# A change to a kernel

A Trainium2 kernel in Tile. Each change is traced through the code before it is run; then its result is given, and at the end why.

## The inputs

From the reference program:

~~~python
D_MODEL = 1024
BATCH = 1
SEQ = 512
DEPTH = 2
CHUNK = 64
N_MIXERS = 2
N_LAYERS_A = (DEPTH + N_MIXERS - 1) // N_MIXERS
N_LAYERS_B = DEPTH // N_MIXERS
CONV_A_WIDTH = 31
CONV_B_WIDTH = 3
N_GROUPS = 4
EXPERTS_PER_GROUP = 8
N_EXPERTS = N_GROUPS * EXPERTS_PER_GROUP
TOP_K = 2
D_EXPERT = D_MODEL // 2
ROUTE_BLOCK = 128
ALPHA = (2.0 * DEPTH) ** 0.25
BETA = (8.0 * DEPTH) ** -0.25
LN_EPS = 1e-5
kernel_name = "hybrid_conv_hmoe_deepnorm_adaln"
_drawn_inputs = setup_inputs
def setup_inputs(seed: int = 0) -> dict:
    key = jax.random.key(seed)
    ks = jax.random.split(key, 26)
    D, F = D_MODEL, D_EXPERT
    nrm = lambda k, shape, s: jax.random.normal(k, shape, jnp.float32) * s
    return {
        "x": nrm(ks[0], (BATCH, SEQ, D), 1.0),
        "c": nrm(ks[1], (BATCH, D), 1.0),
        "ada_w": nrm(ks[2], (DEPTH, D, 6 * D), 0.5 * D ** -0.5),
        "ada_b": nrm(ks[3], (DEPTH, 6 * D), 0.01),
        "a_w_in": nrm(ks[4], (N_LAYERS_A, D, 2 * D), D ** -0.5),
        "a_b_in": nrm(ks[5], (N_LAYERS_A, 2 * D), 0.01),
        "a_w_dw": nrm(ks[6], (N_LAYERS_A, CONV_A_WIDTH, D), CONV_A_WIDTH ** -0.5),
        "a_b_dw": nrm(ks[7], (N_LAYERS_A, D), 0.01),
        "a_ln_g": 1.0 + nrm(ks[8], (N_LAYERS_A, D), 0.01),
        "a_ln_b": nrm(ks[9], (N_LAYERS_A, D), 0.01),
        "a_w_out": nrm(ks[10], (N_LAYERS_A, D, D), BETA * D ** -0.5),
        "a_b_out": nrm(ks[11], (N_LAYERS_A, D), 0.01),
        "b_w_in": nrm(ks[12], (N_LAYERS_B, D, 3 * D), D ** -0.5),
        "b_w_dw": nrm(ks[13], (N_LAYERS_B, CONV_B_WIDTH, D), CONV_B_WIDTH ** -0.5),
        "b_w_out": nrm(ks[14], (N_LAYERS_B, D, D), BETA * D ** -0.5),
        "mix_ln_g": 1.0 + nrm(ks[15], (DEPTH, D), 0.01),
        "mix_ln_b": nrm(ks[16], (DEPTH, D), 0.01),
        "ffn_ln_g": 1.0 + nrm(ks[17], (DEPTH, D), 0.01),
        "ffn_ln_b": nrm(ks[18], (DEPTH, D), 0.01),
        "r_w_group": nrm(ks[19], (DEPTH, D, N_GROUPS), D ** -0.5),
        "r_b_group": nrm(ks[20], (DEPTH, N_GROUPS), 0.01),
        "r_w_expert": nrm(ks[21], (DEPTH, D, N_EXPERTS), D ** -0.5),
        "r_b_expert": nrm(ks[22], (DEPTH, N_EXPERTS), 0.01),
        "e_w_gate": nrm(ks[23], (DEPTH, N_EXPERTS, D, F), D ** -0.5),
        "e_w_up": nrm(ks[24], (DEPTH, N_EXPERTS, D, F), D ** -0.5),
        "e_w_down": nrm(ks[25], (DEPTH, N_EXPERTS, F, D), BETA * F ** -0.5),
    }
def setup_inputs(seed=0):
    import zlib
    import numpy as np
    out = dict(_drawn_inputs(seed))
    spreads = {}
    factors = {'a_b_in': 7.358,
     'a_b_dw': 4.652,
     'a_ln_g': 5.368,
     'a_ln_b': 7.573,
     'a_b_out': 3.825,
     'mix_ln_b': 2.744,
     'ffn_ln_g': 2.949,
     'ffn_ln_b': 8.099,
     'r_b_group': 4.645,
     'r_b_expert': 6.759}
    for name, (base, spread) in spreads.items():
        noise = np.random.default_rng([zlib.crc32(name.encode()), seed]).standard_normal(out[name].shape)
        drawn = base * np.exp(spread * noise) if base else spread * noise
        out[name] = __import__('jax').numpy.asarray(drawn.astype(out[name].dtype))
    for name, factor in factors.items():
        out[name] = (out[name] * factor).astype(out[name].dtype)
    return out
~~~

## The kernel

This version passes the check below. Parts that the changes do not touch are left out, as marked.

~~~python
from collections import deque
from contextlib import ExitStack
from itertools import zip_longest
import concourse.bass as bass
import concourse.tile as tile
from concourse import mybir
from concourse._compat import with_exitstack
F32 = mybir.dt.float32
F32R = mybir.dt.float32r
BF = mybir.dt.bfloat16
I32 = mybir.dt.int32
AF = mybir.ActivationFunctionType
OP = mybir.AluOpType
AX = mybir.AxisListType
ET = mybir.EngineType
D = 1024
SEQ = 512
KD = 8
NQ = 4
DEPTH = 2
NE = 32
NG = 4
CAP = 64
TAPS = 31
ALPHA = (2.0 * DEPTH) ** 0.25
EPS = 1e-5
RING = 6
NW2 = 21
LAST = 3
BIG = 1e30
FAR = 4096.0
PASSES = ((2, 2), (1, 1, 1, 1), (4,), (2, 2), (3, 1), (2, 2), (4,), (2, 2), (2, 2), (3, 1), (4,), (2, 2), (2, 2),
          (2, 2), (4,), (1, 1, 1, 1))
NP = len(PASSES)
SLOTS = [n for p in PASSES for n in p]
FIRST = [sum(len(p) for p in PASSES[:g]) for g in range(NP)]
RANKS = [-2, -1] + [0] * (NE - 2)
for _r, _p in enumerate(sorted(range(2, NE), key=lambda p: (-SLOTS[p], p))):
    RANKS[_p] = _r
STEPS = (0, 1, 1, 1, 1, 1, 1, 0)
TAPS_PE = (0, 0, 0, 0, 0, 0, 0, 10)
TAPS_G = (12, 12, 12, 12, 12, 11, 11, 6)
@with_exitstack
def trunk_kernel(ctx: ExitStack, tc: tile.TileContext, x, c, ada_w, ada_b, a_w_in, a_b_in, a_w_dw, a_b_dw,
# ... lines 45 to 48 left out
    sb = ctx.enter_context(tc.tile_pool(name="sb", bufs=1))
    pp = ctx.enter_context(tc.tile_pool(name="pp", bufs=1, space=bass.MemoryType.PSUM))
    ctx.enter_context(tc.manual_schedule())
    V, S, G, PE = nc.vector, nc.scalar, nc.gpsimd, nc.tensor
    def T(shape, dt, tag, bufs=1):
        return sb.tile(shape, dt, name=tag, tag=tag, bufs=bufs)
    def W(shape, dt=F32):
        return sb.tile(shape, dt, name="w2", tag="w2", bufs=NW2)
    def M(shape, dt=F32):
        return sb.tile(shape, dt, name="w4", tag="w4", bufs=4)
    PB = {"a": 4, "b": 2, "c": 2}
    def P(tag, shape=(128, 512)):
        return pp.tile(list(shape), F32, name="p" + tag, tag=tag, bufs=PB[tag])
    def bc(ap, shape):
        return ap.to_broadcast(shape)
    todo, have = deque(), deque()
    state = {"out": 0}
    ids = {}
    def pump(n=RING):
        while todo and state["out"] < n:
            have.append(todo.popleft()())
            state["out"] += 1
    def unit():
        return have.popleft()
    def done(n=1):
        state["out"] -= n
        pump()
    def R(shape):
        return sb.tile(shape, F32, name="ring", tag="ring", bufs=RING)
    def u_ada(i, r, kp):
        def f():
            t = R([128, 2, 2048])
            nc.sync.dma_start(t, ada_w[i, kp * 256:(kp + 1) * 256, r * 2048:(r + 1) * 2048]
                              .rearrange("(k p) n -> p k n", p=128))
            return t
        return f
    def u_ada1(i, v, kq):
        def f():
            t = R([128, 4, D])
            w = ada_w[i, kq * 512:(kq + 1) * 512, v * D:(v + 1) * D].rearrange("(k p) n -> p k n", p=128)
            for z in (slice(0, 3), slice(3, 4)) if kq else (slice(0, 4),):
                nc.sync.dma_start(t[:, z], w[:, z])
            return t
        return f
    def u_ain(q):
        def f():
            t = R([128, KD, 2, 256])
            for h in (1, 0):
                nc.sync.dma_start(t[:, :, h, :], a_w_in[0, :, h * D + q * 256:h * D + q * 256 + 256]
                                  .rearrange("(k p) n -> p k n", p=128))
            return t
        return f
    def u_bin(nb):
        def f():
            t = R([128, 3, KD, 128])
            for z, part in enumerate((1, 2, 0)):
                nc.sync.dma_start(t[:, z], b_w_in[0, :, part * D + nb * 128:part * D + nb * 128 + 128]
                                  .rearrange("(k p) n -> p k n", p=128))
            return t
        return f
    def u_out(w, h):
        def f():
            t = R([128, 4, D])
            nc.sync.dma_start(t, w[h * 512:(h + 1) * 512, :].rearrange("(k p) n -> p k n", p=128))
            return t
        return f
    def experts(i, g):
        if g == 0:
            return [slice(0, 1), slice(1, 2)]
        if (i, g) not in ids:
            ids[i, g] = [bass.ds(nc.values_load(ids[i][:1, p:p + 1], engines=[ET.SP], min_val=0, max_val=NE - 1), 1)
                         for p in range(FIRST[g], FIRST[g] + len(PASSES[g]))]
        return ids[i, g]
    def u_gu(i, g, u):
        def f():
            n = 4 // len(PASSES[g])
            t = R([128, 4 // n, n, 2, 512])
            for s, e in enumerate(experts(i, g)):
                for z, w in enumerate((e_w_gate, e_w_up)):
                    nc.sync.dma_start(t[:, s, :, z, :], w[i, e, u * n * 128:(u + 1) * n * 128, :]
                                      .rearrange("o (k p) n -> p (o k) n", p=128))
            return t
        return f
    def u_dn(i, g, u):
        def f():
            n = 4 // len(PASSES[g])
            t = R([128, 4 // n, n, D])
            for s, e in enumerate(experts(i, g)):
                nc.sync.dma_start(t[:, s], e_w_down[i, e, u * n * 128:(u + 1) * n * 128, :]
                                  .rearrange("o (k p) n -> p (o k) n", p=128))
            return t
        return f
    def q_ada(i, r):
        return [u_ada(i, r, kp) for kp in range(4)]
    todo += [u_ada1(0, 1, 0), u_ada1(0, 1, 1), u_ain(0), u_ada1(0, 0, 0), u_ada1(0, 0, 1)]
    rest = deque(q_ada(0, 1) + [u_ada1(0, v, kq) for v in (4, 5) for kq in range(2)])
    for nb, n in enumerate(STEPS):
        todo += [u_ain(nb // 2)] if nb and nb % 2 == 0 else []
        todo += [rest.popleft() for _ in range(n)]
    for i in range(DEPTH):
        if i == 1:
            todo += [u_bin(nb) for nb in range(2)]
            for nb in range(2, KD):
                todo += [u_bin(nb), u_ada1(1, 1 + nb // 2, nb % 2)]
        else:
            todo += list(rest)[:-1]
        todo += [u_out((a_w_out, b_w_out)[i][0], h) for h in range(2)]
        todo += [u_ada1(1, 5, 0), u_ada1(1, 5, 1)] if i else list(rest)[-1:] + q_ada(1, 0)
        for g in range(NP):
            n = len(PASSES[g])
            todo += [u_gu(i, g, u) for u in range(2 * n)] + [u_dn(i, g, u) for u in range(n)]
    rows = [W([128, 128]) for _ in range(5)]
    RC = {}
    def prow(E, t, r, ap):
        n = ap.shape[0]
        E.dma_start(rows[t][r:r + n, :], ap)
        return r + n
    r = prow(nc.sync, 0, 0, c.rearrange("o (r p) -> (o r) p", p=128))
    prow(nc.sync, 0, r, ada_b.rearrange("l (r p) -> (l r) p", p=128))
    X = T([128, NQ, D], F32, "X")
    nc.sync.dma_start(X, x[0].rearrange("(q p) d -> p q d", p=128))
    pump(1)
    r = 0
    for name, ap in (("b_in", a_b_in), ("b_dw", a_b_dw), ("ln_g", a_ln_g), ("ln_b", a_ln_b), ("b_out", a_b_out),
                     ("mg", mix_ln_g), ("mb", mix_ln_b), ("fg", ffn_ln_g), ("fb", ffn_ln_b)):
        RC[name] = r
        r = prow(nc.sync, 1, r, ap.rearrange("l (r p) -> (l r) p", p=128))
        if name == "b_out":
            pump(2)
    n1 = r
    prow(nc.sync, 2, 0, a_w_dw[0, :16].rearrange("k (r p) -> (k r) p", p=128))
    prow(nc.sync, 3, 0, a_w_dw[0, 16:].rearrange("k (r p) -> (k r) p", p=128))
    prow(nc.sync, 4, 0, b_w_dw[0].rearrange("k (r p) -> (k r) p", p=128))
    pump()
    def half(q, h):
        return X[:, q, h * 512:(h + 1) * 512]
    def load_router(i):
        t = W([128, KD, NG + NE])
        S.dma_start(t[:, :, :NG], r_w_group[i].rearrange("(k p) n -> p k n", p=128))
        S.dma_start(t[:, :, NG:], r_w_expert[i].rearrange("(k p) n -> p k n", p=128))
        return t
    def fold_router(i, rw, aff, off):
        p = P("c")
        for k in range(KD):
            PE.matmul(p[:, :NG + NE], bc(off[:, k:k + 1], [128, 128]), rw[:, k, :], start=k == 0, stop=k == KD - 1)
        V.tensor_add(rb[:, i, :], rb[:, i, :], p[:, :NG + NE])
        V.tensor_mul(rw, rw, bc(aff[:, :, None], [128, KD, NG + NE]))
    IOTA = dict(allow_small_or_imprecise_dtypes=True)
    jp = W([128, 128], I32)
    G.iota(jp, pattern=[[1, 128]], base=0, channel_multiplier=-1)
    ident = T([128, 128], F32, "ident")
    V.tensor_scalar(ident, jp, 0.0, None, op0=OP.is_equal)
    before = T([128, 128], BF, "before")
    V.tensor_scalar(before, jp, 0.0, None, op0=OP.is_gt)
    ones_b = T([128, 128], BF, "ones_b")
    V.memset(ones_b, 1.0)
    mw = W([128, 128])
    V.memset(mw, 1.0 / D)
    ones = T([128, 32], F32, "ones")
    V.memset(ones, 1.0)
    few = T([128, 6], F32, "few")
    epst, warm, shb = few[:, 0:1], few[:, 1:2], few[:, 2:6]
    V.memset(epst, EPS)
    U = T([128, KD * SEQ], F32, "RC")
    ut = [U[:, (nb % 4) * 544:(nb % 4) * 544 + TAPS - 1 + SEQ] for nb in range(KD)]
    for nb in range(4):
        G.memset(ut[nb][:, :TAPS - 1], 0.0)
    slot = T([128, 128], F32, "slot")
    G.iota(slot, pattern=[[1, 128]], base=0, channel_multiplier=0, **IOTA)
    rev = T([128, NE], F32, "rev")
    G.iota(rev, pattern=[[-1, NE]], base=NE, channel_multiplier=0, **IOTA)
    lim = T([1, 8], F32, "lim")
    G.iota(lim, pattern=[[CAP, 8]], base=0, channel_multiplier=0, **IOTA)
    ecol = T([NE, 4], F32, "ecol")
    G.iota(ecol[:, 0:1], pattern=[[0, 1]], base=0, channel_multiplier=1, **IOTA)
    V.tensor_scalar(ecol[:, 1:2], ecol[:, 0:1], -1.0, float(NE), op0=OP.mult, op1=OP.add)
    V.tensor_scalar(ecol[:, 2:3], ecol[:, 0:1], 2.0, None, op0=OP.is_ge)
    V.tensor_scalar(ecol[:, 3:4], ecol[:, 0:1], 2.0, 0.0, op0=OP.subtract, op1=OP.min)
    rank = T([NE, NE], BF, "rank")
    cap = T([1, NE], BF, "cap")
    for p in range(NE):
        G.memset(rank[:, p:p + 1], float(RANKS[p]))
        G.memset(cap[:, p:p + 1], 32.0 * SLOTS[p])
    side = {}
    for kind in set(PASSES):
        if len(kind) > 1:
            t = side[kind] = T([128, len(kind)], F32, "side%d" % (len(side),))
            V.memset(t, 0.0)
            o = 0
            for s, n in enumerate(kind):
                for _ in range(n):
                    V.memset(t[o:o + 32, s:s + 1], 1.0)
                    o += 32
    rb = T([128, DEPTH, NG + NE], F32, "rb")
    for i in range(DEPTH):
        G.dma_start(rb[:, i, :NG], bc(r_b_group[i:i + 1, :], [128, NG]))
        G.dma_start(rb[:, i, NG:], bc(r_b_expert[i:i + 1, :], [128, NE]))
    colA = T([128, 104], F32, "colA")
    colP = T([128, n1], F32, "colP")
    dwc = W([128, TAPS * 8])
    dwb = T([128, 24], F32, "dwb")
    def columns(t, n, dst):
        p = P("b")
        PE.transpose(p[:, :n], rows[t][:n, :], ident[:n, :n])
        V.tensor_copy(dst, p[:, :n])
    def pcol(name, j, n=1):
        return colP[:, RC[name] + j:RC[name] + j + n]
    columns(0, 104, colA)
    cact = T([128, KD], F32, "cact")
    S.activation(cact, colA[:, :KD], AF.Silu)
    cw = W([128, KD, 32])
    V.tensor_copy(cw, bc(cact[:, :, None], [128, KD, 32]))
    mods = [T([128, 48], F32, f"mods{i}") for i in range(DEPTH)]
    class Ada:
        def __init__(self, i, v, tag, n=2):
            self.i, self.v, self.n, self.tag, self.k, self.p = i, v, n, tag, 0, None
        def step(self, n=1):
            for _ in range(n):
                if self.p is None:
                    self.p = P(self.tag, (128, 256 * self.n))
                w = unit()
                c = 256 * self.n
                for kk in range(4 // self.n):
                    for j in range(4):
                        PE.matmul(self.p[32 * j:32 * j + 32, :], cw[:, self.k, :], w[:, kk, j * c:(j + 1) * c],
                                  start=self.k == 0, stop=self.k == KD - 1)
                    self.k += 1
                done()
            return self
        def copy(self):
            self.s = W([128, 256 * self.n])
            S.activation(self.s, self.p, AF.Copy)
            return self
        def finish(self):
            i, s, n = self.i, self.s, 2 * self.n
            q = P(self.tag, (128, 256 * self.n))
            for b in range(n):
                PE.transpose(q[:, b * 128:(b + 1) * 128], s[:, b * 128:(b + 1) * 128], ident)
            o = self.v * 8
            z = slice(o, o + 4 * n)
            V.tensor_add(mods[i][:, z].rearrange("p (j b) -> p b j", b=n),
                         q.rearrange("p (b j r) -> p b j r", b=n, r=32)[:, :, :, 0],
                         colA[:, 8 + i * 48:][:, z].rearrange("p (j b) -> p b j", b=n))
            for v in (1, 2, 4, 5):
                if self.v <= v < self.v + self.n:
                    V.tensor_scalar(mod(i, v), mod(i, v), 1.0, None, op0=OP.add)
    class AdaV(Ada):
        def __init__(self, i, v, tag, acc):
            super().__init__(i, v, tag, 1)
            self.acc = acc
        def step(self):
            w = unit()
            for kk in range(4):
                for h in range(2):
                    src, a = w[:, kk, h * 512:(h + 1) * 512], self.acc[h]
                    if self.k == 0:
                        V.tensor_scalar(a, src, cact[:, :1], None, op0=OP.mult)
                    else:
                        V.scalar_tensor_tensor(a, src, cact[:, self.k:self.k + 1], a, op0=OP.mult, op1=OP.add)
                self.k += 1
            done()
            return self
        def copy(self):
            self.p = P(self.tag, (128, 256))
            for j in range(4):
                PE.matmul(self.p[32 * j:32 * j + 32, :], ones, self.acc[j // 2][:, j % 2 * 256:j % 2 * 256 + 256],
                          start=True, stop=True)
            return super().copy()
    def mod(i, v):
        return mods[i][:, v * 8:v * 8 + 8]
    def affine(g, b, sc, sh):
        a = T([128, KD], F32, "affA", 2)
        o = T([128, KD], F32, "affB", 2)
        V.tensor_mul(a, g, sc)
        V.tensor_mul(o, b, sc)
        V.tensor_add(o, o, sh)
        return a, o
    def row(cols, scale=1.0, tag="b"):
        res = []
        for h in range(2):
            p = P(tag)
            for b in range(4):
                PE.transpose(p[:, b * 128:(b + 1) * 128], bc(cols[:, h * 4 + b:h * 4 + b + 1], [128, 128]), ident)
            res.append(W([128, 512]))
            S.activation(res[h], p, AF.Copy, scale=scale)
        return res
    def split(hi, lo, x, E=None):
        S.activation(hi, x, AF.Copy)
        (E or V).tensor_sub(lo, x, hi.bitcast(F32))
    def mm3(p, ah, al, bh, bl, start, stop):
        PE.matmul(p, ah, bh, start=start, stop=False)
        PE.matmul(p, ah, bl, start=False, stop=False)
        PE.matmul(p, al, bh, start=False, stop=stop)
    def spread(halves, then=None, between=None):
        st = T([128, 2, 6], F32, "bst", 2)
        for h in range(2):
            V.bn_stats(st[:, h, :], halves[h])
            if between and not h:
                between()
        mv = T([128, 4], F32, "mv", 2)
        V.bn_aggr(mv[:, 0:2], st)
        if then:
            then()
        S.activation(mv[:, 2:3], mv[:, 1:2], AF.Sqrt, bias=epst, scale=1.0)
        return mv
    def invert(mv):
        V.reciprocal(mv[:, 2:3], mv[:, 2:3])
        V.tensor_scalar(mv[:, 3:4], mv[:, 0:1], mv[:, 2:3], -1.0, op0=OP.mult, op1=OP.mult)
    def ln(q, then=None):
        mv = spread([half(q, 0), half(q, 1)], then)
        invert(mv)
        for h in range(2):
            if h:
                V.tensor_scalar(half(q, h), half(q, h), mv[:, 2:3], mv[:, 3:4], op0=OP.mult, op1=OP.add)
            else:
                S.activation(half(q, h), half(q, h), AF.Identity, bias=mv[:, 3:4], scale=mv[:, 2:3])
    def to_channels(q, a, o):
        res = []
        for h in range(2):
            p = P("c", (128, 4, 128))
            t = W([128, 4, 128])
            for b in range(4):
                k = h * 4 + b
                PE.transpose(p[:, b, :], X[:, q, k * 128:(k + 1) * 128], ident)
            for b in range(4):
                k = h * 4 + b
                if h == 0:
                    S.activation(t[:, b, :], p[:, b, :], AF.Identity, bias=o[:, k:k + 1], scale=a[:, k:k + 1])
                else:
                    V.tensor_scalar(t[:, b, :], p[:, b, :], a[:, k:k + 1], o[:, k:k + 1], op0=OP.mult, op1=OP.add)
            res.append(t)
        return res
    def scale_rows(q, a, o):
        for h in range(2):
            G.tensor_mul(half(q, h), half(q, h), a[h])
            G.tensor_add(half(q, h), half(q, h), o[h])
    class Out:
        def __init__(self, grow):
            self.w, self.grow, self.ws, self.u, self.ready = [unit(), unit()], grow, {}, {}, -1
        def fold(self, k):
            self.ws[k] = []
            for h in range(2):
                z = self.w[k // 4][:, k % 4, h * 512:(h + 1) * 512]
                G.tensor_mul(z, z, self.grow[h])
                hi = W([128, 512], F32R)
                S.activation(hi, z, AF.Copy)
                self.ws[k].append((hi, W([128, 512], F32R), z))
        def low(self, k):
            self.ready = k
            for hi, lo, z in self.ws[k]:
                V.tensor_sub(lo, z, hi.bitcast(F32))
            if k % 4 == 3:
                done()
        def early(self, k, u):
            t = W([128, 512], F32R), W([128, 512], F32R)
            split(*t, u)
            self.u[k] = t
        def run(self, uT, pre, uh, ul, extra, turn, copies, logits, choose, fill):
            def u(k):
                if k not in self.u:
                    pre(k)
                    S.activation(uh[:, k, :], uT[k // 2][:, k % 2, :], AF.Copy)
            def u_low(k):
                if k not in self.u:
                    V.tensor_sub(ul[:, k, :], uT[k // 2][:, k % 2, :], uh[:, k, :].bitcast(F32))
                    self.u[k] = uh[:, k, :], ul[:, k, :]
            def prod(k, q, halves=(0, 1)):
                qs = slice(q * 128, (q + 1) * 128)
                ukh, ukl = self.u[k]
                for h in halves:
                    mm3(acc[q, h], ukh[:, qs], ukl[:, qs], *self.ws[k][h][:2], start=k == 0, stop=k == KD - 1)
            last = range(KD - LAST, KD)
            u(0)
            u_low(0)
            if extra:
                rnd.copy().finish()
                self.low(0)
                self.fold(1)
            u(1)
            acc = {(q, h): P("bcaa"[q]) for q in range(NQ) for h in range(2)}
            for k in range(KD):
                if k + 2 < KD:
                    self.fold(k + 2)
                    u(k + 2)
                if k + 1 < KD:
                    u_low(k + 1)
                    if k + 1 > self.ready:
                        self.low(k + 1)
                if extra and k == KD - 3:
                    for q in range(NQ):
                        extra(q)
                if k < KD - LAST:
                    for q in range(NQ):
                        prod(k, q)
            for q in range(NQ):
                if q < 3:
                    for k in last:
                        prod(k, q)
                    if q == 2:
                        turn(0)
                else:
                    for h in range(2):
                        for k in last:
                            prod(k, q, (h,))
                        if h == 0:
                            turn(1)
                for h in range(2):
                    V.scalar_tensor_tensor(half(q, h), half(q, h), ALPHA, acc[q, h], op0=OP.mult, op1=OP.add)
                ln(q, (lambda: copies(q - 2)) if q >= 2 else None)
            turn(2)
            copies(2)
            logits(0)
            logits(1)
            if fill.n > 1:
                fill.step()
            turn(3)
            copies(3)
            logits(2)
            logits(3)
            choose()
            fill.step(2)
    xT = [M([128, 2, SEQ]) for _ in range(4)]
    for k in range(KD):
        p = P("a")
        for q in range(NQ):
            PE.transpose(p[:, q * 128:(q + 1) * 128], X[:, q, k * 128:(k + 1) * 128], ident)
        if k % 2:
            S.activation(xT[k // 2][:, k % 2, :], p, AF.Copy)
        else:
            V.tensor_copy(xT[k // 2][:, k % 2, :], p)
    Ada(0, 1, "b", 1).step(2).copy().finish()
    hT = T([128, KD, SEQ], F32, "RB")
    for k in range(KD):
        if k % 3 == 2:
            S.activation(hT[:, k, :], xT[k // 2][:, k % 2, :], AF.Copy, scale=mod(0, 1)[:, k:k + 1])
        else:
            V.tensor_scalar(hT[:, k, :], xT[k // 2][:, k % 2, :], mod(0, 1)[:, k:k + 1], None, op0=OP.mult)
    def columns_of_taps():
        for t, n, dst in ((1, n1, colP), (2, 128, dwc[:, :128]), (3, 120, dwc[:, 128:]), (4, 24, dwb)):
            columns(t, n, dst)
    class Shift:
        def spread(self):
            self.c = W([128, KD, 32])
            V.tensor_copy(self.c, bc(mod(0, 0)[:, :, None], [128, KD, 32]))
        def step(self, w):
            p = P("b", (128, 128))
            for k in range(KD):
                for j in range(4):
                    PE.matmul(p[32 * j:32 * j + 32, :], self.c[:, k, :], w[:, k, j // 2, j % 2 * 128:j % 2 * 128 + 128],
                              start=k == 0, stop=k == KD - 1)
            self.s = W([128, 128])
            S.activation(self.s, p, AF.Copy)
        def finish(self):
            q = P("b", (128, 128))
            PE.transpose(q, self.s, ident)
            V.tensor_add(shb.rearrange("p (h e) -> p h e", h=2), q.rearrange("p (h e r) -> p h e r", h=2, r=32)[:, :, :, 0],
                         pcol("b_in", 0, 16).rearrange("p (h e) -> p h e", h=2)[:, :, :2])
    uT = [M([128, 2, SEQ]) for _ in range(4)]
    vt = [uT[k // 2][:, k % 2, :] for k in range(KD)]
    def conv(nb):
        u = ut[nb]
        def src(j):
            return u[:, j:j + SEQ], dwc[:, j * 8 + nb:j * 8 + nb + 1]
        ne, ng = TAPS_PE[nb], TAPS_G[nb]
        vp = W([128, 512])
        for j in range(ng):
            a, wj = src(j)
            z = W([128, 512]) if j else vp
            S.activation(z, a, AF.Copy, scale=wj)
            if j:
                G.tensor_add(vp, vp, z)
        if ne:
            pe = P("a")
            for j in range(ne):
                PE.matmul(pe, diag[nb][j // 4][:, j % 4, :], src(ng + j)[0], start=j == 0, stop=j == ne - 1)
        acc = [P("b"), P("b")]
        for n, j in enumerate(range(ng + ne, TAPS)):
            a, wj = src(j)
            if n == 1 and nb >= 2:
                V.scalar_tensor_tensor(acc[n], a, wj, m0, op0=OP.mult, op1=OP.subtract)
            elif n < 2:
                V.tensor_scalar(acc[n], a, wj, 0.0 if n else pcol("b_dw", nb), op0=OP.mult, op1=OP.add)
            else:
                V.scalar_tensor_tensor(acc[n % 2], a, wj, acc[n % 2], op0=OP.mult, op1=OP.add)
        if nb == KD - 1:
            V.tensor_add(vp, vp, acc[1])
            V.tensor_add(vp, vp, pe)
            V.tensor_add(vt[nb], vp, acc[0])
        else:
            t = W([128, 512])
            V.tensor_copy(t, acc[1])
            V.tensor_add(t, t, acc[0])
            if ne:
                V.tensor_add(t, t, pe)
            G.tensor_add(vt[nb], vp, t)
    diag = {}
    def build_diag(nb):
        diag[nb] = [W([128, 4, 128]) for _ in range(0, TAPS_PE[nb], 4)]
        for j in range(TAPS_PE[nb]):
            t = TAPS_G[nb] + j
            S.activation(diag[nb][j // 4][:, j % 4, :], ident, AF.Copy, scale=dwc[:, t * 8 + nb:t * 8 + nb + 1])
    def moments(k):
        sq = W([128, 512])
        S.activation(sq, vt[k], AF.Square)
        for z, src in enumerate((vt[k], sq)):
            for q in range(NQ):
                PE.matmul(pm[32 * q:32 * q + 32, z, :], mw[:, 32 * q:32 * q + 32], src[:, q * 128:(q + 1) * 128],
                          start=k == 0 and z == 0, stop=k == KD - 1 and z == 1)
    def gate(nb):
        pg, pa = pga[nb]
        b = shb if nb < 2 else pcol("b_in", 0, 16)
        sg = W([128, 512])
        S.activation(sg, pg, AF.Sigmoid, bias=b[:, 2 + nb:3 + nb] if nb < 2 else b[:, 8 + nb:9 + nb], scale=1.0)
        V.scalar_tensor_tensor(ut[nb][:, TAPS - 1:], pa, b[:, nb:nb + 1], sg, op0=OP.add, op1=OP.mult)
# ... lines 563 to 566 left out
    for nb in range(KD):
# ... lines 568 to 571 left out
        for p, h in ((pg, 1), (pa, 0)):
# ... lines 573 to 584 left out
            if nb == 0:
                first.step()
                if not h:
                    first.copy()
                    columns_of_taps()
            if h and full:
# ... lines 591 to 597 left out
        if nb % 2 == 1:
            done()
        if nb == 2:
            p = P("c")
            PE.matmul(p, mw, vt[0], start=True, stop=True)
            m0 = W([128, 512])
            S.activation(m0, p, AF.Copy, scale=float(KD))
        if nb > 2:
            moments(nb - 3)
# ... lines 607 to 618 left out
        if rounds[0].k == KD:
            full = rounds.pop(0).copy()
        if nb == 5:
            grow = row(mod(0, 2), tag="a")
# ... lines 623 to 631 left out
    moments(KD - 2)
    rnd = rounds[0]
    moments(KD - 1)
    S.activation(warm, epst, AF.Sqrt)
# ... lines 636 to 642 left out
    V.scalar_tensor_tensor(mm[:, 3], mm[:, 1], -1.0, mm[:, 2], op0=OP.mult, op1=OP.mult)
    rnd.step()
    aff, off = affine(pcol("mg", 0, 8), pcol("mb", 0, 8), mod(0, 4), mod(0, 3))
    res = Out(grow)
    res.fold(0)
    rsb = [W([128, 512]) for _ in range(2)]
    for z in range(2):
# ... lines 650 to 654 left out
        else:
            S.activation(rsb[z], pr, AF.Copy)
    fold_router(0, rw, aff, off)
    rnd.step()
    def add_bias(q):
        for h in range(2):
            G.tensor_add(half(q, h), half(q, h), gb[h])
    def conv_norm(k):
        V.tensor_mul(vt[k], vt[k], rsb[0])
        V.tensor_add(vt[k], vt[k], rsb[1])
        S.activation(vt[k], vt[k], AF.Silu, bias=pcol("ln_b", k), scale=pcol("ln_g", k))
    pre = conv_norm
    for i in range(DEPTH):
        small = W([128, 512])
        def part(o, *shape):
            n = 1
            for d in shape:
                n *= d
            t = small[:, o:o + n]
            return t if len(shape) == 1 else t.rearrange("p (a b) -> p a b", a=shape[0])
# ... lines 675 to 677 left out
        O = T([128, NQ, NE], BF, "r_O")
# ... lines 679 to 682 left out
        def turn(q):
            hr[q] = [P("b", (128, 4, 128)) for _ in range(2)]
            for k in range(KD):
                PE.transpose(hr[q][k // 4][:, k % 4, :], X[:, q, k * 128:(k + 1) * 128], ident)
        def copies(q):
            for h in range(2):
                t = W([128, 4, 128])
                if h and q == NQ - 1:
                    V.tensor_copy(t, hr[q][h])
                else:
                    S.activation(t, hr[q][h], AF.Copy)
                hr[q][h] = t
        def logits(q):
            p = P("a")
            for k in range(KD):
                PE.matmul(p[:, :3 * (NG + NE)].rearrange("p (r n) -> p r n", r=3), hr[q][k // 4][:, k % 4, :],
                          bc(rw[:, k, None, :], [128, 3, NG + NE]), start=k == 0, stop=k == KD - 1)
            V.tensor_add(Lg[:, q, :], p[:, :NG], rb[:, i, :NG])
            V.tensor_add(Ew[:, q, :], p[:, NG:NG + NE], rb[:, i, NG:])
# ... lines 702 to 705 left out
        def first_max(dst, m, src, kk):
            sh = list(src.shape)
            V.tensor_reduce(m, src, axis=AX.X, op=OP.max)
            yield
            V.tensor_tensor(dst, src, bc(m[:, :, None], sh), op=OP.is_equal)
            yield
            V.tensor_mul(dst, dst, bc(rev[:, None, NE - sh[2]:], sh))
            yield
            V.tensor_reduce(kk, dst, axis=AX.X, op=OP.max)
            yield
            V.tensor_tensor(dst, dst, bc(kk[:, :, None], sh), op=OP.is_equal)
        def choose():
            for _ in zip_longest(first_max(e1, Fl(m1), El, Fl(kk)), first_max(go, gm, Lg, kg)):
                pass
            V.scalar_tensor_tensor(Ew, o1, -BIG, Ew, op0=OP.mult, op1=OP.add)
            for _ in first_max(e2, Fl(m2), El, Fl(kk)):
                pass
            V.tensor_add(O, o1, o2)
            V.tensor_mul(by_group(O), by_group(O), bc(go[:, :, :, None], [128, NQ, NG, NE // NG]))
        def by_group(t):
            return t.rearrange("p q (g e) -> p q g e", g=NG)
# ... lines 727 to 737 left out
        for q in range(NQ):
            for j in range(q):
                PE.matmul(pos[:, q, :NE], ones_b, O[:, j, :], start=j == 0, stop=False)
            PE.matmul(pos[:, q, :NE], before, O[:, q, :], start=q == 0, stop=True)
        flex.step(flex.n - 1).copy()
        VW = W([128, 2, NQ, NE])
        V.scalar_tensor_tensor(VW[:, 0], pos[:, :, :NE], FAR, O, op0=OP.add, op1=OP.mult)
        V.tensor_scalar(VW[:, 0], VW[:, 0], -FAR, None, op0=OP.add)
        def hits(dst, e):
            V.tensor_tensor(dst, bc(slot[:, None, :dst.shape[2]], dst.shape), bc(e[:, :, None], dst.shape),
                            op=OP.is_equal)
        def onehot(t, g, at):
            o = s = 0
            while s < len(PASSES[g]):
                n = PASSES[g].count(PASSES[g][s])
                c = 32 * PASSES[g][s]
                e = FIRST[g] + s
                sh = [128, t.shape[1], n, c]
                V.tensor_tensor(t[:, :, o:o + n * c].rearrange("p q (n c) -> p q n c", c=c),
                                bc(slot[:, None, None, :c], sh), bc(at[:, :, e:e + n, None], sh), op=OP.is_equal)
                s += n
                o += n * c
        def single(g, at, dt):
            t = W([128, NQ, 128], dt)
            onehot(t, g, at)
            return t, None
        def pair(Q, at):
            if Q == NP // 2:
                return single(NP - 1, at, F32R)
            t = [W([128, 2, 256], F32R) for _ in range(2)]
            for h in range(2):
                for j in range(2):
                    onehot(t[h][:, :, j * 128:j * 128 + 128], 2 * Q - 1 + j, at[:, 2 * h:2 * h + 2])
            return t
        def oh(Q, q, j=None):
            if ohs[Q][1] is None:
                return ohs[Q][0][:, q, :]
            r = ohs[Q][q // 2][:, q % 2, :]
            return r if j is None else r[:, j * 128:j * 128 + 128]
        def xe(Q, k, j=None):
            r = xes[Q][k // 4][:, k % 4, :]
            return r if j is None or Q % (NP // 2) == 0 else r[:, j * 128:j * 128 + 128]
# ... lines 780 to 804 left out
        V.scalar_tensor_tensor(kc[:, 1:2], cntc[:NE, :1], 2.0 * NE, ecol[:, 1:2], op0=OP.mult, op1=OP.add)
        S.activation(kc[:, 0:1], cntc[:NE, :1], AF.Copy)
        V.scalar_tensor_tensor(rk[:, 2, 2:], rk[:, 0, 2:], kc[:, 1:2], rk[:, 1, 2:], op0=OP.is_gt, op1=OP.mult,
                               accum_out=kc[:, 1:2])
# ... lines 809 to 811 left out
        def by_expert(z):
            p = P("a")
            for q in range(NQ):
                PE.transpose(p[:NE, q * 128:(q + 1) * 128], VW[:, z, q, :], ident)
            t = W([NE, 512])
            S.activation(t, p[:NE, :], AF.Copy)
            return t
        def by_place(t, tag):
            p = P("a", (128, NQ, 128))
            for q in range(NQ):
                PE.matmul(p[:, q, :NE], t[:, q * 128:(q + 1) * 128], perm, start=True, stop=True)
            d = T([128, NQ, NE], F32, tag)
            V.tensor_copy(d, p[:, :, :NE])
            return d
# ... lines 826 to 851 left out
        def counts():
            nbs = W([1, NE + 1])
            V.tensor_reduce(nbs[:, :NE], nbf[:, 1], axis=AX.X, op=OP.add)
            V.tensor_reduce(nbs[:, NE:], nbs[:, :NE], axis=AX.X, op=OP.max)
            V.tensor_copy(nbi, nbs)
        def cmat(ohq, C=None):
            p = P("c")
            for q in range(NQ):
                PE.transpose(p[:, q * 128:(q + 1) * 128], ohq(q), ident)
            if C is None:
                C = W([128, 512], F32R)
            S.activation(C, p, AF.Copy)
            return C
        def slot_weights(ohq, e, kind):
            n = len(kind)
            p = P("c")
            for q in range(NQ):
                PE.matmul(p[:, :n], ohq(q), Wd[:, q, e:e + n], start=q == 0, stop=q == NQ - 1)
            w = T([128, 5], F32, "ws", 4)
            if n == 1:
                V.tensor_copy(w[:, 4:5], p[:, :1])
            else:
                V.scalar_tensor_tensor(w[:, :n], p[:, :n], 1.0, side[kind], op0=OP.mult, op1=OP.mult,
                                       accum_out=w[:, 4:5])
            return w[:, 4:5]
        def add_out(q, d, p):
            V.tensor_add(half(q, d), half(q, d), p)
        def combine(pend, j):
            if pend is not None:
                C, ys = pend
                q, d = divmod(j, 2)
                p = P("b")
                for z in range(2):
                    PE.matmul(p, C[:, q * 128:(q + 1) * 128], ys[d][z], start=z == 0, stop=z == 1)
                add_out(q, d, p)
        def block(e, rest, eid, tiles):
# ... lines 888 to 893 left out
            for h, xt in enumerate((xa, xb)):
                p = P("c")
                for q in range(NQ):
                    for z, src in enumerate((nh, nl)):
                        PE.matmul(p.rearrange("p (k n) -> p k n", n=128), t[:, q, :],
                                  src[:, 4 * h:4 * h + 4, q * 128:(q + 1) * 128], start=q == 0 and z == 0,
                                  stop=q == NQ - 1 and z == 1)
                S.activation(xt, p, AF.Copy)
                p = P("c", (128, 4, 128))
                for b in range(4):
# ... lines 904 to 938 left out
        def blocks(j):
            return nc.values_load(nbi[:1, j:j + 1], min_val=0, max_val=SEQ // CAP)
# ... lines 941 to 955 left out
        def residual(q, tag):
            sums[q] = [P(tag), P(tag)]
            for d in range(2):
                PE.matmul(sums[q][d], ident, half(q, d), start=True, stop=False)
        pend = None
        for g, kind in enumerate(PASSES):
# ... lines 962 to 972 left out
            for k in range(KD):
# ... lines 974 to 979 left out
                if k % per == per - 1:
                    done()
                if g == 1:
                    if k == 0:
                        arow, brow = row(pcol("mg", i * 8, 8), ALPHA), row(pcol("mb", i * 8, 8), ALPHA)
                        for q in range(NQ):
                            scale_rows(q, arow, brow)
                    for item in {3: (0,), 4: (1, 2), 5: (3, 4), 6: (5, 6)}.get(k, ()):
                        combine(pend, item)
                elif k:
                    combine(pend, k - 1)
                if g == 0:
                    if k in (0, 2, 4):
                        gather(0, k + 2)
                    if k == 1:
                        flex.finish()
                    elif k == 5:
                        counts()
                        ohs.append(pair(1, Vd))
                if i == 0 and g == NP - 1 and k == 0:
                    nxt_aff = affine(pcol("fg", 0, 8), pcol("fb", 0, 8), mod(1, 1), mod(1, 0))
                if i == DEPTH - 1 and g == NP - 1 and k == 6:
                    arow, brow = row(pcol("fg", i * 8, 8)), row(pcol("fb", i * 8, 8))
                if k == 5 and g:
                    ws = slot_weights(ohq, FIRST[g], kind)
                    C = cmat(ohq)
            hid = W([128, 512])
            S.activation(hid, pgu[0], AF.Silu)
            if g == NP - 1:
                S.activation(warm, epst, AF.Sqrt)
            V.tensor_mul(hid, hid, pgu[1])
            combine(pend, 7)
            def ahead(n):
                if Q < NP // 2:
                    first = g == max(0, 2 * Q - 1)
                    if first and n == 0:
                        xes.append([M([128, 4, 256]) if Q + 1 < NP // 2 else W([128, 4, 128]) for _ in range(2)])
                    for k0 in (2 * n,) if Q == 0 else (4 * j + 2 * n,):
                        gather(Q + 1, k0)
            ahead(0)
            pt = P("b")
            for b in range(4):
                PE.transpose(pt[:, b * 128:(b + 1) * 128], hid[:, b * 128:(b + 1) * 128], ident)
            hT = W([128, 512])
            V.tensor_copy(hT, pt)
            ahead(1)
            pd = [P("a"), P("a")]
            for f in range(4):
                if f % per == 0:
                    w = unit()
                order = [(d, s) for d in range(2) for s in range(ns)]
                if g == NP - 1 and f == 3:
                    order.sort(key=lambda t: t[1])
                for d, s in order:
                    a, b = cols[s]
                    PE.matmul(pd[d][a:b, :], hT[:, f * 128 + a:f * 128 + b],
                              w[:, s, f % per, d * 512:(d + 1) * 512], start=f == 0, stop=f == 3)
                if f % per == per - 1:
                    done()
                    if g == 0:
                        if f < per:
                            GF = row(mod(i, 5))
                            t = by_expert(1)
                            ahead(2)
                            Wd = by_place(t, "Wd")
                            C = cmat(ohq)
                        else:
                            ws = slot_weights(ohq, FIRST[g], kind)
                            ahead(3)
                if g == NP - 1 and f < 2 + i:
                    residual(f, ("ba", "bca")[i][f])
            ys = [W([128, 512]) for _ in range(2)]
            for d in range(2):
                V.scalar_tensor_tensor(ys[d], pd[d], ws, GF[d], op0=OP.mult, op1=OP.mult)
            for d in range(2):
                y = W([128, 512], F32R), W([128, 512], F32R)
                split(*y, ys[d])
                ys[d] = y
            pend = (C, ys)
            if j == 1 and Q + 2 <= NP // 2:
                ohs.append(pair(Q + 2, Vd))
        if dbg is not None and stop == f"moe{i}":
            for j in range(8):
                combine(pend, j)
            nc.sync.dma_start(dbg.rearrange("(q p) d -> p q d", p=128), X)
            return
        C, ys = pend
        mvs = {}
        def total(q):
            for d in range(2):
                for z in range(2):
                    PE.matmul(sums[q][d], C[:, q * 128:(q + 1) * 128], ys[d][z], start=False, stop=z == 1)
        if i == DEPTH - 1:
            for n in range(NQ + 1):
                if n < NQ:
                    total(n)
                    if n == 2:
                        residual(3, "a")
                    mvs[n] = spread(sums[n])
                if n == 0:
                    continue
                q, mv = n - 1, mvs[n - 1]
                invert(mv)
                for h in range(2):
                    t = half(q, h)
                    if h == 0 or q == NQ - 1:
                        V.scalar_tensor_tensor(t, sums[q][h], mv[:, 0:1], arow[h], op0=OP.subtract, op1=OP.mult)
                        V.scalar_tensor_tensor(t, t, mv[:, 2:3], brow[h], op0=OP.mult, op1=OP.add)
                    else:
                        S.activation(t, sums[q][h], AF.Identity, bias=mv[:, 3:4], scale=mv[:, 2:3])
                        G.tensor_mul(t, t, arow[h])
                        G.tensor_add(t, t, brow[h])
                    nc.sync.dma_start(out[0, q * 128:(q + 1) * 128, h * 512:(h + 1) * 512], t)
            break
        aff, off = nxt_aff
        hh = T([128, KD, SEQ], F32R, "RB")
        hl = T([128, KD, SEQ], F32R, "RC")
        uT = [M([128, 2, SEQ]) for _ in range(4)]
        def channels(q):
            ch[q] = to_channels(q, aff, off)
        def parts_of(q):
            qs = slice(q * 128, (q + 1) * 128)
            for h, t in enumerate(ch[q]):
                split(hh[:, 4 * h:4 * h + 4, qs], hl[:, 4 * h:4 * h + 4, qs], t, G)
        def weights(w, parts, E=None):
            res = []
            for z, h in parts:
                s = W([128, 4, 128], F32R), W([128, 4, 128], F32R)
                split(*s, w[:, z, 4 * h:4 * h + 4, :], E)
                res.append(s)
            return res
        def products(z, qs):
            for k in range(KD):
                wh, wl = ws[2 * z + k // 4]
                mm3(pw[z][:, qs], wh[:, k % 4, :], wl[:, k % 4, :], hh[:, k, qs], hl[:, k, qs], start=k == 0,
                    stop=k == KD - 1)
        parts = [(z, h) for z in range(3) for h in range(2)]
        ch, pw, ws = {}, [], []
        w = unit()
        def normalize(q):
            mv = mvs[q]
            invert(mv)
            for h in range(2):
                S.activation(half(q, h), sums[q][h], AF.Identity, bias=mv[:, 3:4], scale=mv[:, 2:3])
        def plain(z, q):
            if z == len(pw):
                pw.append(P("a"))
            for k in range(KD):
                PE.matmul(pw[z][:, q * 128:(q + 1) * 128], w[:, z, k, :], ch[q][k // 4][:, k % 4, :], start=k == 0,
                          stop=k == KD - 1)
        total(0)
        mvs[0] = spread(sums[0])
        total(1)
        mvs[1] = spread(sums[1], None, lambda: normalize(0))
        residual(2, "a")
        total(2)
        normalize(1)
        channels(0)
        mvs[2] = spread(sums[2])
        residual(3, "b")
        total(3)
        plain(0, 0)
        channels(1)
        normalize(2)
        mvs[3] = spread(sums[3])
        parts_of(0)
        plain(1, 0)
        plain(0, 1)
        channels(2)
        normalize(3)
        parts_of(1)
        plain(2, 0)
        plain(1, 1)
        plain(2, 1)
        channels(3)
        plain(0, 2)
        plain(1, 2)
        plain(2, 2)
        parts_of(2)
        parts_of(3)
        plain(0, 3)
        plain(1, 3)
        plain(2, 3)
        done()
        for nb in range(KD):
            if nb:
                ws = nxt
                pw = [P("a") for _ in range(3)]
                for z in range(3):
                    products(z, slice(0, 512))
            if nb + 1 < KD:
                nxt = weights(unit(), parts)
                done()
            if nb > 1 and nb % 2:
                rnd.copy().finish()
            if 0 < nb < KD - 1:
                if nb % 2:
                    rnd = AdaV(1, 2 + nb // 2, "c", [W([128, 512]) for _ in range(2)])
                rnd.step()
            if nb == 1:
                arow, brow = row(pcol("fg", 0, 8), tag="b"), row(pcol("fb", 0, 8), tag="b")
                for q in range(NQ):
                    scale_rows(q, arow, brow)
            if nb == 3:
                grow = row(mod(1, 2), tag="c")
            if nb == KD - 2:
                rw = load_router(1)
            if nb == KD - 1:
                aff, off = affine(pcol("mg", 8, 8), pcol("mb", 8, 8), mod(1, 4), mod(1, 3))
                fold_router(1, rw, aff, off)
                res = Out(grow)
                for k in range(2):
                    res.fold(k)
                    res.low(k)
                    res.early(k, uT[0][:, k, :])
            sg = W([128, 512])
            S.activation(sg, pw[0], AF.Copy)
            u = W([128, SEQ])
            V.tensor_mul(u, sg, pw[1])
            t = W([128, 512])
            V.tensor_scalar(t, u, dwb[:, 16 + nb:17 + nb], None, op0=OP.mult)
            for j in (1, 2):
                V.scalar_tensor_tensor(t[:, j:], u[:, :SEQ - j], dwb[:, (2 - j) * 8 + nb:(2 - j) * 8 + nb + 1], t[:, j:],
                                       op0=OP.mult, op1=OP.add)
            V.tensor_mul(uT[nb // 2][:, nb % 2, :], t, pw[2])
        pre = lambda k: None
_INS = ['x', 'c', 'ada_w', 'ada_b', 'a_w_in', 'a_b_in', 'a_w_dw', 'a_b_dw', 'a_ln_g', 'a_ln_b', 'a_w_out', 'a_b_out',
        'b_w_in', 'b_w_dw', 'b_w_out', 'mix_ln_g', 'mix_ln_b', 'ffn_ln_g', 'ffn_ln_b', 'r_w_group', 'r_b_group',
        'r_w_expert', 'r_b_expert', 'e_w_gate', 'e_w_up', 'e_w_down']
_OUTS = [((1, 512, 1024), 'float32')]
def kernel(**inputs):
    import numpy as _np
    import concourse.bacc as _bacc
    import concourse.tile as _tile
    from concourse import mybir as _mybir
    from concourse.bass_utils import run_bass_kernel_spmd as _run
    nc = _bacc.Bacc("TRN2", target_bir_lowering=False, num_devices=1)
    arrays, args = {}, []
    for name in _INS:
        a = _np.ascontiguousarray(inputs[name])
        arrays[f"in_{name}_dram"] = a
        args.append(nc.dram_tensor(f"in_{name}_dram", a.shape, _mybir.dt.from_np(a.dtype), kind="ExternalInput").ap())
    for i, (shape, dtype) in enumerate(_OUTS):
        dt = _mybir.dt.from_np(_np.dtype(dtype))
        args.append(nc.dram_tensor(f"out_{i}_dram", shape, dt, kind="ExternalOutput").ap())
    with _tile.TileContext(nc) as tc:
        trunk_kernel(tc, *args)
    r = _run(nc, [arrays], core_ids=[0])
    got = tuple(r.results[0][f"out_{i}_dram"] for i in range(len(_OUTS)))
    return got[0]
~~~

## The check

Each version is built for the chip and then run in the instruction-level simulator with its race detector on. The run must end, and the outputs must be finite and agree with the reference within bounds. A version can fail by a data race, a semaphore race, a deadlock, NaN or inf, wrong values, a read of memory that it has not written, or a refusal by the build. The simulator fills memory that was never written with NaN and refuses most reads of bytes that still belong to an earlier tile. Tile gives a tile its slot at its first write; tiles of one tag take their slots in the order in which the code first writes them, while other ready work may be reordered; a deadlock over slots is found when the kernel is built.

## Change 1, to the kernel above

~~~diff
--- before.py
+++ after.py
@@ -293,9 +293,9 @@
                 if self.v <= v < self.v + self.n:
                     V.tensor_scalar(mod(i, v), mod(i, v), 1.0, None, op0=OP.add)
     class AdaV(Ada):
-        def __init__(self, i, v, tag, acc):
+        def __init__(self, i, v, tag, room):
             super().__init__(i, v, tag, 1)
-            self.acc = acc
+            self.acc, self.s = (room[:, 0], room[:, 1]), room[:, 2, :256]
         def step(self):
             w = unit()
             for kk in range(4):
@@ -313,7 +313,8 @@
             for j in range(4):
                 PE.matmul(self.p[32 * j:32 * j + 32, :], ones, self.acc[j // 2][:, j % 2 * 256:j % 2 * 256 + 256],
                           start=True, stop=True)
-            return super().copy()
+            S.activation(self.s, self.p, AF.Copy)
+            return self
     def mod(i, v):
         return mods[i][:, v * 8:v * 8 + 8]
     def affine(g, b, sc, sh):
@@ -1172,9 +1173,14 @@
                 done()
             if nb > 1 and nb % 2:
                 rnd.copy().finish()
+                if nb == KD - 1:
+                    done()
             if 0 < nb < KD - 1:
+                if nb == 1:
+                    state["out"] += 1
+                    room = R([128, 8, 512])
                 if nb % 2:
-                    rnd = AdaV(1, 2 + nb // 2, "c", [W([128, 512]) for _ in range(2)])
+                    rnd = AdaV(1, 2 + nb // 2, "c", room[:, 3 * (nb // 2 % 2):])
                 rnd.step()
             if nb == 1:
                 arow, brow = row(pcol("fg", 0, 8), tag="b"), row(pcol("fb", 0, 8), tag="b")
~~~

### Trace

1. The diff, hunk by hunk.
- Hunk 1: `AdaV.__init__` takes `room`; `self.acc` becomes `room[:, 0]`, `room[:, 1]` and `self.s` becomes `room[:, 2, :256]`, all views of a "ring" tile rather than "w2" tiles.
- Hunk 2: `AdaV.copy` writes `self.s` from the PSUM tile `self.p` (tag "c") on ScalarE; the `W([128, 256])` of the parent's `copy` is gone.
- Hunk 3: at nb == 1, `state["out"] += 1` and `room = R([128, 8, 512])` (tag "ring", RING = 6); AdaV receives `room[:, 3 * (nb // 2 % 2):]`; at nb == 7 one more `done()`.

2. Shape and space. `room` is 8 × 512 × 4 = 16384 bytes per partition; `R([128, 2, 2048])` is also 16384. The ring does not grow. Three rounds of three "w2" tiles are removed, which only slows that rotation; `bufs=NW2` is unchanged.

3. Indices. nb = 1: offset 0, acc rows 0, 1, s row 2. nb = 3: offset 3, rows 3, 4, s row 5. nb = 5: 5 // 2 % 2 = 0, rows 0, 1, 2 again. All are below 8. Is row 0 rewritten before round one is read? `rnd.copy().finish()` of round one runs at nb = 3; round three first writes at nb = 5, in the same tile, so Tile tracks that write after the reads.

4. Writers before readers. At `self.k == 0`, `V.tensor_scalar(a, src, cact[:, :1], ...)` writes both acc halves whole before any accumulation. `S.activation(self.s, self.p, AF.Copy)` writes all 128 × 256 of `s`; `finish` has n = 2 × 1 = 2 and reads `s[:, 0:128]`, `s[:, 128:256]`. All operands are fp32 SBUF on VectorE, ScalarE and TensorE, with PSUM read by ScalarE: legal.

5. Queue order. For layer 1, `todo` holds: bin0, bin1, bin2, ada(2,0), bin3, ada(2,1), bin4, ada(3,0), bin5, ada(3,1), bin6, ada(4,0), bin7, ada(4,1), out0, out1, ada(5,0), ada(5,1), then expert units. The diff adds no `unit()` call, so each pop still meets the same item. `have` must not run empty with one unit less in flight; that is counted below.

6. Counting before nb = 1. `done()` calls `pump()` with n = 6, so `state["out"]` is 6 after each call while `todo` has items. `w = unit()` takes bin0; the `done()` after `plain(2, 3)` leaves out = {bin1, bin2, ada(2,0), bin3, ada(2,1), bin4}. nb = 0: bin1 is split, `done()` issues ada(3,0). nb = 1: `nxt = weights(unit(), parts)` consumes bin2, `done()` issues bin5. Out is now {ada(2,0), bin3, ada(2,1), bin4, ada(3,0), bin5}: six tiles in six slots, none with a reader issued yet. The lines 941 to 955 are left out; step 6 assumes no change of the count there, as the printed `pump` restores 6 at every `done()`.

7. The seventh tile. `state["out"] += 1` makes 7, after the pump has already filled the ring. `room` takes its slot at its first write. That write is in `rnd.step()`: `w = unit()` is ada(2,0), and the first instruction is `V.tensor_scalar(a, src, cact[:, :1], None, op0=OP.mult)` with `src = w[:, 0, 0:512]` and `a = room[:, 0]`. Tiles of one tag are first written in code order, so the DMA of bin5 (issued by the preceding `done()`) gets its slot before `room`. bin5 takes the slot that bin2 frees.

8. Which slot can `room` get? Each of the six holders is tested for release without this VectorE instruction.
- ada(2,0): its readers are the eight instructions of this step, each writing `room`. It cannot free first. With rotating slot assignment, `room` is six allocations after ada(2,0) and would need exactly this slot.
- ada(2,1), ada(3,0): readers write `room` too (nb = 2 step; nb = 3 step in rows 3, 4). Neither frees first.
- bin3: read at nb = 2 by `weights(unit(), parts)`, with E = None, so `split` runs `S.activation(hi, x, AF.Copy)` and `V.tensor_sub(lo, x, hi.bitcast(F32))`. These are later in the code on VectorE.
- bin4, bin5: the same, at nb = 3 and nb = 4.

9. Can bin3 be split ahead of the stalled instruction? If VectorE keeps code order, as `tc.manual_schedule()` suggests, the `tensor_sub` lines stand behind the stalled `tensor_scalar`; the Trainium skill (PSUM — Partial Sum Buffer) states that the VectorE queue is strict FIFO. Then no slot frees. If ready work is reordered instead, the split writes twelve new "w2" tiles, which must be first written in code order. Ahead of them in the code at nb = 1 are the tiles of `row(...)` (four) and `sg`, `u`, `t`. Those depend on `pw` and PSUM "b", not on `room`. So the w2 order alone does not block: `V.tensor_mul(u, sg, pw[1])` could pass the stalled instruction under reordering. The w2 load then is `ws` (12, freed after products of nb = 1), `nxt` (12), arow/brow (4), three small tiles and `cw`, against 21 slots; the bin3 split needs twelve more while nb = 2 products free bin2's parts progressively. That escape is not excluded by counts. It exists only with a free-pool slot choice and reordering of VectorE work across a whole iteration; the manual schedule speaks against it.

10. Later counts, were step 8 passed. The step's `done()` brings 7 to 6 with no pump, so five units plus `room` follow. nb = 2: each `done()` issues one unit; `have` keeps at least four. nb = 7: no `weights`; `rnd.copy().finish()` ends the use of `room`, and the extra `done()` issues a unit into its slot. `Out(grow)` pops out0, out1, both issued earlier. The bookkeeping balances from then on; the excess is confined to the first step at nb = 1, where the reservation came one `done()` too late.

11. Removed waits. The slot waits of the nine w2 tiles go; ordering on `room` rows rests on Tile's access tracking, and the PSUM "c" use in `copy` and `finish` is unchanged.

12. Weighing. Indices, writers and operands close. The fault is seven live tiles of tag "ring" against six slots at the first `V.tensor_scalar` of nb = 1, where the oldest holder is that instruction's own input and the others are released only by later VectorE work. In code order this is a cycle over slots, which the build finds. The one way out is the reordering of step 9. The forecast is a deadlock.

Verdict before the run: it deadlocks (chance of passing: 17 in 100).

### Result

The version deadlocked.

~~~text
DeadlockException: Deadlock detected!
Tile ring_11711 (needed by I-11712, InstTensorScalarPtr from kernel.py::305) is waiting for a slot of tag 'ring' (without tag= or offset=, a tile's tag is its name) of pool 'sb' (bufs=6); all of that tag's slots are held by ring_11263, ring_11277, ring_11289, ring_11569, ring_11597, ring_11707.
Tile pa_11775 (needed by I-11824, InstMatmult from kernel.py::340) is waiting for a slot of tag 'a' of pool 'pp' (bufs=4); all of that tag's slots are held by pa_11609, pa_11610, pa_11773, pa_11774.
If the tiles on a line above must be live at the same time, raise bufs= for their tag or give some of them another tag.
  line 1231, in kernel: with _tile.TileContext(nc) as tc:
~~~

## Trying a fix

Step 8 found it: `ring_11711` is `room`, needed by the `V.tensor_scalar` of `AdaV.step`, against six held slots; the `pa_11775` line is likely its consequence. The reservation must precede the `done()` that issues bin5, leaving bin2's slot, freed by its splits, for `room`.

~~~diff
--- before.py
+++ after.py
@@ -1171,4 +1171,6 @@
             if nb + 1 < KD:
                 nxt = weights(unit(), parts)
+                if nb == 1:
+                    state["out"] += 1
                 done()
             if nb > 1 and nb % 2:
@@ -1178,5 +1180,4 @@
             if 0 < nb < KD - 1:
                 if nb == 1:
-                    state["out"] += 1
                     room = R([128, 8, 512])
                 if nb % 2:
~~~

At nb = 1 the count goes 6, 7, 6, so `done()` issues nothing: five units plus `room` fill six slots. `room` waits only for bin2's splits, already in the code. The step's `done()` then issues bin5 into ada(2,0)'s slot. `have` keeps four or more units until nb = 7 returns the slot. The remaining risk is a different fault hidden by the deadlock, such as the shifted "w2" rotation; that looks small. Chance of passing: 88 in 100.

The patched version passed the check.

The run confirms that the reservation before the `done()` of nb = 1 lets the build and the check finish, without a run on a chip. It cures the fault. Against the original kernel, the reservation gives up one unit of prefetch: bin5 is issued one `done()` later, and five units stay beside `room` until nb = 7. By the same count, raising it before the `done()` of nb = 0 would also leave a slot for `room`. That the wait on tag 'a' was only a consequence is borne out, since it went with the same patch.

## Why change 1 failed

Tiles of one tag that must be live together cannot exceed its `bufs`; the rule comes from the message. `pump` knows only `state["out"]`, so a tile that it does not issue has to be counted before the `done()` that would fill its slot. In the original kernel the accumulators were "w2" tiles, so at these lines the ring held only what `pump` counted.

On a chip. The build stops while the instructions are being ordered, so no program exists and nothing reaches a chip.

The trace in hindsight. Steps 6 to 8 decided it, and they hold: six units in flight after the `done()` of nb = 1, the reservation one `done()` too late, and `room` needing a slot at the first `V.tensor_scalar` of `rnd.step()`. Step 6 rested on left-out lines for the count of 6; the six holders in the message agree with it. Step 8 also reasoned with rotating slot assignment, which the finding did not need. The result settles step 9 for this build: no reordering of the bin3 split freed a slot. The later counts of step 10 were not reached in the failing version; the patched version keeps the same extra `done()` at nb = 7 and passed.

To carry over. When a tile is added to a tag whose slots a prefetch counter keeps full, check that the count is raised before the refill that precedes the tile's first write. List the live tiles at that write against `bufs`, and check whether any holder can be released without the new tile.
